# A change to a kernel

A Trainium2 kernel in raw Bass. Each change is traced through the code before it is run; then its result is given, and at the end why.

## The inputs

From the reference program:

~~~python
D_MODEL = 1024
BATCH = 1
SEQ = 1024
DEPTH = 2
HEAD_DIM = 64
N_MIXERS = 2
A_Q_HEADS = 16
A_KV_HEADS = 4
A_HALF_WINDOW = 128
B_GROUPS = ((128, 1), (512, 4), (2048, 16))
B_Q_HEADS = 8
B_KV_HEADS = 2
D_FF = -(-8 * D_MODEL // (3 * 256)) * 256
A_QKV = (A_Q_HEADS + 2 * A_KV_HEADS) * HEAD_DIM
B_QKV = len(B_GROUPS) * (B_Q_HEADS + 2 * B_KV_HEADS) * HEAD_DIM
A_OUT = A_Q_HEADS * HEAD_DIM
B_OUT = B_Q_HEADS * HEAD_DIM
N_A_LAYERS = (DEPTH + 1) // 2
N_B_LAYERS = DEPTH // 2
RMS_EPS = 1e-6
NEG = -1e30
DEPTH_2 = 1
MIX_WIDTH = D_MODEL
SSM_WIDTH = MIX_WIDTH // 2
CONV_WIDTH = MIX_WIDTH - SSM_WIDTH
SSM_GROUP = 16
SSM_N_GROUPS = SSM_WIDTH // SSM_GROUP
SSM_STATE = 64
CONV_HEAD_DIM = 64
CONV_N_HEADS = CONV_WIDTH // CONV_HEAD_DIM
CONV_K = 3
DT_MIN = 0.001
DT_MAX = 0.1
EPS = 1e-6
IN_COLS = 2 * SSM_WIDTH + 4 * CONV_WIDTH
_drawn_inputs = setup_inputs
def setup_inputs(seed=0):
    out = dict(first_inputs(seed))
    for name, value in second_inputs(seed + 1).items():
        if name != "x":
            out[name + "_2"] = value
    return out
def setup_inputs(seed=0):
    import zlib
    import numpy as np
    out = dict(_drawn_inputs(seed))
    spreads = {}
    factors = {'norm_mix': 4.277,
     'a_sink': 62.376,
     'norm_gain_2': 3.372,
     'ssm_a_re_2': 64.0,
     'ssm_a_im_2': 49.672,
     'ssm_log_dt_2': 51.712,
     'ssm_b_re_2': 64.0,
     'ssm_b_im_2': 64.0,
     'ssm_c_re_2': 64.0,
     'ssm_c_im_2': 64.0,
     'ssm_d_2': 3.426,
     'b_glu_2': 200.0,
     'final_norm_gain_2': 23.882}
    for name, (base, spread) in spreads.items():
        noise = np.random.default_rng([zlib.crc32(name.encode()), seed]).standard_normal(out[name].shape)
        drawn = base * np.exp(spread * noise) if base else spread * noise
        out[name] = jnp.asarray(drawn.astype(out[name].dtype))
    for name, factor in factors.items():
        out[name] = (out[name] * factor).astype(out[name].dtype)
    return out
~~~

## The kernel

This version passes the check below. Parts that the changes do not touch are left out, as marked.

~~~python
from contextlib import ExitStack
import concourse.bass as bass
import numpy as np
from concourse import mybir
F32 = mybir.dt.float32
F32R = mybir.dt.float32r
ALU = mybir.AluOpType
ACT = mybir.ActivationFunctionType
P = 128
D = 1024
S = 1024
KC = D // P
ST = S // P
# ... lines 14 to 24 left out
TB = 8
NB = S // TB
# ... lines 27 to 32 left out
        self.first = first
# ... lines 34 to 49 left out
class Ledger:
    def __init__(self):
        self.used, self.freed, self.of = [0] * 4, [0] * 4, {}
    def add(self, name, d, frees=1, readies=1):
        self.used[d] += readies
        self.of[name] = (d, self.used[d], self.freed[d])
        self.freed[d] += frees
    def block(self, name, counts, frees):
        self.of[name] = (list(self.used), list(self.freed))
        self.used = [a + b for a, b in zip(self.used, counts)]
        self.freed = [a + b for a, b in zip(self.freed, frees)]
class Stream:
    def __init__(self):
        self.last, self.dmas, self.of = [None] * 3, [0] * 3, {}
    def add(self, name, s, last, dmas=1):
        self.dmas[s] += dmas
        self.of[name] = (s, self.last[s], 16 * self.dmas[s])
        self.last[s] = last
    def block(self, name, counts, lasts):
        self.of[name] = (list(self.last), list(self.dmas))
        self.last = list(lasts)
        self.dmas = [a + n for a, n in zip(self.dmas, counts)]
STEPS = FF // P
# ... lines 73 to 78 stand in the diff
               "S4": ("A12", "S2", ALU.subtract, "P3"), "S1": ("A21", "A22", ALU.add, "P5")}
LAST_READER = {"A11": "S3", "A12": "S4", "S3": "S2", "S2": "S4"}
LAST_PLACES = ((2, 3, 0, 2, 3, 0, 2, 3), (2, 3, 0, 1, 2, 3, 2, 3))
KEPT = ("P1", "P7", "P3", "P6")
ADDED = ("X0", "Y1", "X1", "Y0")
# ... lines 84 to 89 stand in the diff
SQUARES_B = 12288
SQUARES_A = 20480
HALVES = (0, 2, 1, 3)
# ... lines 93 to 97 left out
def bank_use(bank, what, u):
    return len(BANK_USES[bank]) * u + BANK_USES[bank].index(what)
# ... lines 100 to 103 left out
def units():
    a, b = slopes(16), slopes(24)
    out = [Unit(0, j, 0, 1, 3, -P, 0, a[4 * j:4 * j + 4]) for j in range(4)]
    for g, dil in enumerate((1, 4, 16)):
# ... lines 108 to 203 left out
def two_blocks_kernel(nc, x, x_rows, c, ada_tiles, columns, ffn_w_in, ffn_w_out, a_tiles, a_w_out, a_sink,
# ... lines 205 to 207 left out
    ACC, WTS = plan_accumulators(), plan_weights()
    ctx = ExitStack()
    with ctx:
# ... lines 211 to 214 left out
        with ExitStack() as parts:
            def part(name, shape):
                return parts.enter_context(nc.sbuf_tensor(name, shape, F32R))
# ... lines 218 to 232 left out
        ones = sb("ones", [P, 1])
        vec = sb("vec", [P, 176])
        mod = sb("mod", [P, 2, 48])
        gain = sb("gain", [P, NORMS, KC])
# ... lines 237 to 265 left out
        for u, lay in ((3, LAY[0]), (9, LAY[1])):
            width = P * UNITS[u].chunks
            lay["third"] = hT[:, 0:2, :].rearrange("p k t -> p (k t)")[:, 0:4 * width].rearrange("p (h w) -> p h w", h=4)
# ... lines 269 to 286 left out
        rows_at = {(what, g): ROWS_AT + ROWS * (2 * g + i) for g in range(3) for i, what in enumerate(("near", "length"))}
# ... lines 288 to 302 left out
        token_raw = {name: quarter(arena[:, at:at + 2048]) for name, at in (("T1", 0), ("T2", 2048), ("T3", 4096), ("T4", 24576))}
        token_low = {"T1": quarter(flat(hid_low)[:, 0:2048]), "T2": quarter(flat(hid_low)[:, 2048:4096]),
                     "T3": quarter(flat(hid_high)[:, 0:2048]), "T4": quarter(t4_parts[:, 0, :])}
        token_high = {"T1": quarter(flat(hid_high)[:, 2048:4096]), "T2": quarter(gate_place[:, :, :].rearrange("p m t -> p (m t)")),
                      "T3": quarter(w_high_flat[:, 0:2048]), "T4": quarter(t4_parts[:, 1, :])}
        part_at = {"A11": (1, 0), "A12": (1, 512), "A21": (1, 1024), "A22": (1, 1536),
                   "S1": (2, 0), "S2": (2, 512), "S3": (2, 1024), "S4": (2, 1536)}
        part_raw = {name: wpair[d][:, at:at + 512] for name, (d, at) in part_at.items()}
# ... lines 311 to 316 stand in the diff
        hid_low_at = [h_low[:, 2 * b:2 * b + 2, HALF:S] for b in range(2)] + [quarter(flat(hid_high)[:, 0:1024])]
        hid_high_at = [hT_high[:, 2:4, HALF:S]] * 2 + [quarter(w_high_flat[:, 0:1024])]
        bank = {"a": psum[:, 3072:3584], "b": psum[:, 3584:4096], "c": psum[:, 2048:2560], "e": psum[:, 2560:3072]}
# ... lines 320 to 328 left out
        squares_b = arena[:, SQUARES_B:SQUARES_B + 8192].rearrange("p (k t) -> p k t", t=S)
        squares_a = arena[:, SQUARES_A:SQUARES_A + 8192].rearrange("p (k t) -> p k t", t=S)
# ... lines 331 to 336 left out
        cpow = cp_.rearrange("p (r c j h) -> p r c j h", r=2, c=NP, j=TB + 1)
# ... lines 338 to 346 left out
        u_blk = h_flat[:, 0:4096].rearrange("p (g i h) -> p i g h", g=NG, i=TB)
        uT = h_flat[:, 4096:8192].rearrange("p (g b) -> p g b", g=NG)
        turned = h_flat[:, 0:4096].rearrange("p (r c b) -> p r c b", r=2, c=NP)
        y_blk = h_flat[:, 4096:8192].rearrange("p (j f) -> p j f", j=TB)
        s_prev = win_.rearrange("p (r c b) -> p r c b", r=2, c=NP)
        bpow = zs_.rearrange("p (r c i h) -> p r c i h", r=2, c=NP, i=TB)
        by_lag = [t_[at:at + GC, 0:2048].rearrange("p (g j h) -> p g j h", g=NP, j=TB) for at in (0, 32)]
# ... lines 354 to 426 left out
        part_high_ready = sem("part_high_ready")
        part_split = sem("part_split")
        first_done = sem("first_done")
# ... lines 430 to 442 left out
        token_high_ready = sem("token_high_ready")
# ... lines 444 to 462 left out
        sum_a = sem("sum_a")
        sum_b = sem("sum_b")
# ... lines 465 to 487 left out
        def acc_number(name):
            return ACC[name][:2]
# ... lines 490 to 495 stand in the diff
        def combined_number(f, s, name):
            return 4 * s + (84 * f + COMBINED.index(name) - 3)
        def kept_number(f, s, name):
            return 4 * s + (84 * f + KEPT.index(name) - 3)
        def added_number(f, s, name):
            return 4 * s + (84 * f + ADDED.index(name) - 3)
        def read_by(last):
            if last[0] == "downs":
                return down_done, KC * STEPS * (last[1] + 1)
            if last[0] == "product":
                return product_done, product_number(last[1], STEPS - 1, last[2])
            if last[0] in ("kv", "q0", "q1"):
                return proj_ready[1], bank_use(1, last[0] + "1", last[1]) + 1
            if last[0] == "u step":
                return u_step, last[1] + 1
            d, number = acc_number(last)
            return acc_ready[d], number
# ... lines 513 to 515 left out
        def first_place(what, half):
            at = S * ("kv", "q0", "q1").index(what) + HALF * half
# ... lines 518 to 531 left out
        def s_place(t):
# ... lines 533 to 536 left out
            return lay["s"][:, n - 1] if n else lay["third"]
# ... lines 538 to 548 left out
        def as_f32(ap):
            return ap.bitcast(F32)
# ... lines 551 to 557 left out
        def _(sp):
            def into(name):
                s, last, _ = WTS[name]
                if last:
                    done, number = read_by(last)
                    sp.wait_ge(done, number)
# ... lines 564 to 570 left out
            def load_mix(what, u):
                w, landed = into((what, u))
                tiles, first = (a_tiles, 0) if u < 4 else (b_tiles, 4)
# ... lines 574 to 582 stand in the diff
                                 wout_rows[f][:, bass.ds(s, 1), HALF * h:HALF * h + HALF]).then_inc(down_landed[h], 16)
                def step(s, first=False, last=None):
                    if not last:
                        if not first:
                            sp.wait_ge(combined, combined_number(f, s, "S1"))
                            part("A21", s + 1)
# ... lines 589 to 591 left out
                    if not last:
                        sp.wait_ge(product_done, product_number(f, s, "P1"))
                        part("A11", s, ahead=1)
                        sp.wait_ge(product_done, product_number(f, s, "P2"))
                        part("A12", s + 1)
                        if first:
                            sp.wait_ge(combined, combined_number(f, s, "S1"))
                            part("A21", s + 1)
                        sp.wait_ge(part_split, operand_number(f, s, OPERANDS, "A22"))
                        part("A22", s + 1)
# ... lines 602 to 607 left out
                done, number = read_by(lasts[1])
                sp.wait_ge(done, number)
                for name in FIRST_TURN:
                    part(name, 0)
                done, number = read_by(lasts[0])
# ... lines 613 to 624 stand in the diff
                        step(2 * i + (2 + b))
                step(STEPS - 2)
                step(STEPS - 1, last=following)
# ... lines 628 to 645 left out
            done, number = read_by(("q1", 3))
            sp.wait_ge(done, number)
# ... lines 648 to 662 left out
            done, number = read_by(("q1", 9))
            sp.wait_ge(done, number)
# ... lines 665 to 685 left out
            done, number = read_by(("u", 3))
            sp.wait_ge(done, number)
# ... lines 688 to 693 left out
            d, number = acc_number(("y", 3))
            sp.wait_ge(acc_ready[d], number)
            sp.dma_start(x_early, x_kept[:, 0:4, :]).then_inc(x_back, 16)
            load_out(4)
            d, number = acc_number(("y^T", 3))
            sp.wait_ge(acc_ready[d], number)
# ... lines 700 to 712 left out
        def _(pool):
# ... lines 714 to 721 left out
            nc.gpsimd.memset(ones[:, :], 1.0).then_inc(const_ready, 1)
# ... lines 723 to 766 left out
            def first_tokens(f):
                def token(name, x, y, k):
                    nc.gpsimd.tensor_tensor(token_raw[name][:, k, :], token_raw[x][:, k, :], token_raw[y][:, k, :], ALU.subtract).then_inc(token_made, 1)
                def third(k):
                    pool.wait_ge(shifted, KC * (2 * f + 1) + k + 5)
                    token("T3", "T2", "T3", k)
                def second(k):
                    pool.wait_ge(token_made, TOKEN_PIECES * f + 8)
                    token("T2", "T2", "T1", k)
                def combine(name, s=1):
# ... lines 777 to 780 left out
                        else:
                            pool.wait_ge(combined, combined_number(f, s, v))
                    if s > 1:
# ... lines 784 to 799 stand in the diff
                second(2)
                second(3)
                combine("S1")
# ... lines 803 to 841 left out
            for r, (b_ap, c_ap) in enumerate(((ssm_b_re_2, ssm_c_re_2), (ssm_b_im_2, ssm_c_im_2))):
# ... lines 843 to 948 left out
        def _(pe):
            def take(name):
                d, number, freed = ACC[name]
# ... lines 952 to 1014 left out
            def tile_of(name, k):
                pe.wait_ge(tile_split, SPLITS.index(name) + 1)
# ... lines 1017 to 1085 left out
            def turn(t):
# ... lines 1087 to 1179 left out
            def feed(l, f):
# ... lines 1181 to 1183 left out
                def first_step():
# ... lines 1185 to 1187 left out
                    for k in range(KC):
                        pe.wait_ge(h_ready, KC * (2 * l + 1) + k + 1)
                        names = ("A11", "A21") if k < 4 else ("A12", "A22")
                        pe.wait_ge(part_split, first_number(f, names[1]))
# ... lines 1192 to 1195 left out
                        if k % 4 == 3:
                            mm.then_inc(first_done, 1)
                def product(s, name, operand, dst, high_of, low_of, start=True):
                    pe.wait_ge(part_split, operand_number(f, s, OPERANDS, operand))
# ... lines 1200 to 1294 left out
            def alpha(m, g):
                turn, place = 3 * m + g, alpha_place(m, g)
# ... lines 1297 to 1302 left out
                if turn > 1:
                    pe.wait_ge(alpha_read, turn - 1)
                for n, q in enumerate((0, 2, 1, 3)):
                    if n > 1:
                        pe.wait_ge(pick_step, 4 * turn + n - 1)
                    part, dst = slice(32 * q, 32 * q + 32), place[:, 256 * q:256 * q + 256]
                    nc.tensor.matmul(dst, pick_exact[part, m, :], share_high[part, g, :], start=True, stop=False, tile_position=(32 * q, 0))
                    nc.tensor.matmul(dst, pick_exact[part, m, :], share_low[part, g, :], start=False, stop=True,
# ... lines 1311 to 1323 left out
            def alphas(turns):
                for turn in turns:
                    alpha(turn // 3, turn % 3)
# ... lines 1327 to 1358 left out
            for j, n in CONVS[2:]:
                project_h(("conv", j, n))
                if (j, n) == (0, 2):
# ... lines 1362 to 1370 stand in the diff
                    pe.wait_ge(rstd_ready, 5)
                    for i in range(TB):
# ... lines 1373 to 1382 left out
            def lag_pair(d, k, r):
                for q in range(2):
                    rows, cc = slice(NS * q, NS * q + NS), 4 * d + k
                    mm = nc.tensor.matmul(acc[2 + d % 2][0:GC, HALF * q + P * k:HALF * q + P * k + P], bpow[rows, r, cc, TB - 1, :],
                                          cpow[rows, r, cc, 0:TB, :], start=r == 0, stop=r == 1)
# ... lines 1388 to 1414 left out
            for n in range(4):
                high, low = tile_of(("u", n), 2)
                pairs = [(k, d) for k in (2 * n, 2 * n + 1) for d in range(4)]
                for k, d in pairs if n < 3 else sorted(pairs, key=lambda kd: kd[1]):
                    if k == 0:
                        take(("u", d))
                    for i in range(2):
                        dst, at = acc[d][:, HALF * i:HALF * i + HALF], slice(2 * d + i, S, TB)
# ... lines 1423 to 1479 left out
            pe.wait_ge(lag_landed, 2 * 16 * TB)
# ... lines 1481 to 1497 left out
            for e in range(4):
# ... lines 1499 to 1501 left out
                split_products(dst, HALVES, lambda k: high[:, k, cols], lambda k: low[:, k, cols], lambda k: yT_high[k], lambda k: yT_low[k],
                               (lambda k: pe.wait_ge(turned_split, HALVES.index(k) + 1)) if e == 0 else None).then_inc(ready, 1)
# ... lines 1504 to 1544 left out
        def _(act):
            def ready(name):
                d, number = ACC[name][:2]
                act.wait_ge(acc_ready[d], number)
# ... lines 1549 to 1552 left out
            def copy(dst, name, src=None, scale=1.0):
                a = ready(name)
                nc.scalar.activation(dst, a if src is None else src(a), ACT.Copy, scale=scale).then_inc(acc_free[ACC[name][0]], 1)
            def norm(n, wait_chunk, between=None):
# ... lines 1557 to 1573 left out
                for k in range(KC):
# ... lines 1575 to 1578 left out
                    if n in (1, 3):
                        if k >= 4:
                            nc.scalar.activation(token_raw["T4"][:, k - 4, :], whole[:, k, 0:HALF], ACT.Identity, bias=shift)
                        ins = nc.scalar.activation(token_raw["T3" if k < 4 else "T2"][:, k % 4, :], whole[:, k, HALF:S], ACT.Identity, bias=shift)
                    ins.then_inc(shifted, 1)
            def first_highs(f):
                d, number = acc_number(("wo", f, KC - 1))
                act.wait_ge(acc_ready[d], number)
                for name in FIRST_TURN:
                    act.wait_ge(part_landed[name], 16 * (STEPS * f + 1))
                    nc.scalar.activation(part_high[name], part_raw[name], ACT.Copy).then_inc(part_high_ready, 1)
                down_highs(f, 0, 0)
            def down_highs(f, s, h):
# ... lines 1592 to 1600 stand in the diff
                            else:
# ... lines 1602 to 1608 stand in the diff
                def hidden_high(s, b, first=False):
                    act.wait_ge(hid_made, 2 * s + (2 * STEPS * f + 2))
                    if not first and b < 2:
                        act.wait_ge(down_done, 8 * s + 176 * f)
                    nc.scalar.activation(hid_high_at[b], hid_raw[b], ACT.Copy).then_inc(hid_high_made, 1)
# ... lines 1614 to 1617 left out
                def keep(s, name, dst, src):
                    act.wait_ge(product_done, product_number(f, s, name))
                    nc.scalar.activation(dst, src, ACT.Copy).then_inc(product_kept, 1)
                def second_step():
                    keep(1, "P1", gate_half[:, 0, :], bank["a"])
                    down_highs(f, 0, 1)
                    token("T2")
                    high(1, "S1")
                    high(1, "A22", first=True)
                    high(2, "A11")
                    gate(1, "X0")
                    high(2, "A12")
                    keep(1, "P7", hid_raw[1][:, 1, :], bank["e"])
                    keep(1, "P3", gate_half[:, 1, :], bank["c"])
                    token("T4")
                    keep(1, "P6", hid_raw[1][:, 0, :], bank["a"])
                    high(2, "S3")
# ... lines 1635 to 1637 left out
                    high(2, "S2")
                    high(2, "S4")
                    high(2, "S1")
                    high(2, "A22")
                def step(s, b, last=False):
                    keep(s, "P1", gate_half[:, 0, :], bank["a"])
                    down_highs(f, s - 1, 1)
                    if not last:
                        high(s + 1, "A11")
                    gate(s, "X0")
                    if not last:
                        high(s + 1, "A12")
                    keep(s, "P7", hid_raw[b][:, 1, :], bank["e"])
                    if not last:
                        high(s + 1, "S3")
                    keep(s, "P3", gate_half[:, 1, :], bank["c"])
                    keep(s, "P6", hid_raw[b][:, 0, :], bank["a"])
                    if not last:
                        high(s + 1, "S2")
                        high(s + 1, "S4")
# ... lines 1658 to 1660 left out
                        last()
                    else:
                        high(s + 1, "S1")
# ... lines 1664 to 1678 stand in the diff
                    for b in range(2):
                        step(2 * i + (2 + b), b)
                step(STEPS - 2, 0)
                step(STEPS - 1, 2, last=following)
                down_highs(f, STEPS - 1, 1)
            def tile_highs(name):
# ... lines 1685 to 1687 left out
                nc.scalar.activation(high, whole, ACT.Copy).then_inc(tile_high, 1)
            def queries(u, m, half):
# ... lines 1690 to 1692 left out
                nc.scalar.activation(half_of(LAY[a.layer]["q"][:, u % 2, m, :], half, a.dil), by_dilation(src, a.dil), ACT.Copy,
# ... lines 1694 to 1707 left out
            def turned_copy(t):
# ... lines 1709 to 1713 left out
                nc.scalar.activation(LAY[UNITS[u].layer]["pt"][:, t % 2, 0:cols], psum[:, 2048:2048 + cols], ACT.Copy).then_inc(pt_read, 1)
# ... lines 1715 to 1741 left out
            def o_highs(layer, k):
                nc.scalar.activation(o_high[layer][k], LAY[layer]["oT"][:, k, :], ACT.Copy).then_inc(o_high_ready, 1)
# ... lines 1744 to 1757 left out
            for t in range(4):
                nc.scalar.activation(scaled_ident[:, t, :], ident[:, :], ACT.Copy, scale=rst[:, 0, 4, t:t + 1]).then_inc(scaled_ready, 1)
            for k in range(KC):
                act.wait_ge(gg_ready, k + 1)
                a = ready(("xn", k))
                nc.scalar.activation(xT[:, k, :], a, ACT.Identity, bias=mod[:, 0, k:k + 1], scale=gain[:, 0, k:k + 1]).then_inc(
                    acc_free[ACC[("xn", k)][0]], 1)
                copied(("xn", k))
                nc.scalar.activation(hT_high[:, k, :], xT[:, k, :], ACT.Copy).then_inc(shifted, 1)
# ... lines 1767 to 1783 left out
            for g in range(3):
                act.wait_ge(share_ready, g + 1)
                nc.scalar.activation(share_high[:, g], share[:, g], ACT.Copy).then_inc(share_high_ready, 1)
            for m in range(4):
                act.wait_ge(mixed, m + 1)
                nc.scalar.activation(o_high[1][m], LAY[1]["oT"][:, m, :], ACT.Copy).then_inc(o_high_ready, 1)
# ... lines 1790 to 1793 left out
            for k in range(KC):
                ffn_done(1, k)
                nc.scalar.activation(hT_high[:, k, :], xT[:, k, :], ACT.Copy, scale=gain[:, 5, k:k + 1]).then_inc(gained, 1)
                nc.scalar.activation(squares_a[:, k, :], xT[:, k, :], ACT.Square).then_inc(sq_a, 1)
# ... lines 1798 to 1809 left out
            for j in range(4):
# ... lines 1811 to 1813 left out
                nc.scalar.activation(conv_y, conv_v[:, 0:S], ACT.Copy, scale=vec[:, CONV_W + j:CONV_W + j + 1]).then_inc(conv_tap, 1)
# ... lines 1815 to 1826 left out
            def y_highs(n):
                v = y_conv[:, n, :] if n < 4 else y_ssm[:, n - 4, :]
                nc.scalar.activation(y_high[n], v, ACT.Copy).then_inc(y_high_ready, 1)
# ... lines 1830 to 1836 left out
            for d in range(4):
                nc.scalar.activation(u_blk[:, 2 * d], ready(("u", d))[:, 0:HALF].rearrange("p (g h) -> p g h", g=NG),
                                     ACT.Copy, scale=r_token[:, 2 * d:2 * d + 1]).then_inc(acc_free[d], 1)
# ... lines 1840 to 1850 left out
            def turned_highs(f):
                copied(("y^T", f))
                nc.scalar.activation(yT_high[f], yT[:, f, :], ACT.Copy).then_inc(turned_high, 1)
# ... lines 1854 to 1878 left out
            for n, m in enumerate(OUT_TURN):
                copied(("out", m))
                if m < KC - 1:
                    nc.scalar.activation(x_gained[m], x_last[m], ACT.Copy, scale=vec[:, GAINS + 48 + m:GAINS + 49 + m]).then_inc(gained_last, 1)
# ... lines 1883 to 1891 left out
        def _(dve):
# ... lines 1893 to 1897 left out
            def ready(name):
                d, number = ACC[name][:2]
                dve.wait_ge(acc_ready[d], number)
# ... lines 1901 to 1906 left out
            def copy(dst, name, src=None):
                a = ready(name)
                nc.vector.tensor_copy(dst, a if src is None else src(a)).then_inc(free(name), 1)
# ... lines 1910 to 1924 left out
            def sum_squares(n, k):
                if k > 0:
# ... lines 1927 to 1930 left out
                    total = squared(n, 0)[:, rows]
                    nc.vector.tensor_tensor(total, total, squared(n, k)[:, rows], ALU.add).then_inc(squares_summed, 1)
            def last_product(l, g):
                k, n = KC - 1, 1 + 2 * l
                d, number, _ = ACC[("wo", l, k)]
                for h in range(2):
                    rows = slice(HALF * h, HALF * h + HALF)
                    dve.wait_ge(acc_ready[d], number - 1 + h)
# ... lines 1939 to 1941 left out
                    else:
# ... lines 1943 to 1946 left out
                        total = squared(n, 0)[:, rows]
                        nc.vector.tensor_tensor(total, total, squared(n, k)[:, rows], ALU.add).then_inc(half_summed, 1)
# ... lines 1949 to 1955 left out
            def deviations(n):
                if n == 2:
                    copy(sums_kept, ("norm sum", 2), lambda a: a[:, 0:256])
                    a = ready(("norm tokens", 2))[:, 0:256].rearrange("p (h q r) -> p q h r", h=2, q=4)[:, :, :, 0]
                    total = var[:, n, :].rearrange("p (q h) -> p q h", h=2)
                else:
                    sum_squares(n, KC - 1)
                    total, a = var[:, n, :], ready(("norm sum", n))[:, 0:ST]
                nc.vector.tensor_scalar(total, a, 1.0 / D, EPS, ALU.mult, ALU.add).then_inc(acc_free[3], 1)
# ... lines 1965 to 1975 left out
            def normalise(n):
# ... lines 1977 to 1981 left out
                if n < 4:
                    l, at = n // 2, 24 * (n % 2) + 8
                    after(nc.vector.scalar_tensor_tensor(gain[:, n, :], mod[:, l, at:at + 8], 1.0, g, ALU.add, ALU.mult))
                else:
                    after(nc.vector.tensor_copy(gain[:, n, :], g))
                spread = ready(("norm spread", n))
                def low(k):
                    dve.wait_ge(shifted, KC * n + k + 1)
                    if n == 2:
                        dve.wait_ge(x_stored, 16 * KC)
                    if n in (1, 3) and k < 4:
                        dve.wait_ge(token_made, TOKEN_PIECES * (n // 2) + k + 1)
                    at = 24 * (n % 2) + k
                    v, shift = (h_whole if n % 2 else h_whole_mix)[:, k, :], mod[:, n // 2, at:at + 1]
                    nc.vector.scalar_tensor_tensor((h_low if n % 2 else h_low_mix)[:, k, :], v, shift, as_f32(hT_high[:, k, :]), ALU.add, ALU.subtract).then_inc(h_ready, 1)
                for k in range(KC):
                    dst = h_whole if n % 2 else h_whole_mix
                    nc.vector.scalar_tensor_tensor(dst[:, k, :], xT[:, k, :], gain[:, n, k:k + 1], spread, ALU.mult, ALU.mult).then_inc(scaled, 1)
# ... lines 2000 to 2006 left out
            def first_lows(f, names):
                for name in names:
# ... lines 2009 to 2019 stand in the diff
                        if v in RAW:
                            dve.wait_ge(part_landed[v], 16 * s + 16 * (STEPS * f + 1))
                        else:
                            dve.wait_ge(combined, combined_number(f, s, v))
                    dve.wait_ge(product_done, product_number(f, s - 1, freeing))
                    nc.vector.tensor_tensor(part_raw[name], part_raw[x], part_raw[y], op).then_inc(combined, 1)
# ... lines 2026 to 2033 stand in the diff
                    nc.vector.tensor_tensor(down_low[h], down_raw[h], as_f32(down_high[h]), ALU.subtract).then_inc(down_split, 1)
                def hidden_low(s, b):
                    dve.wait_ge(hid_high_made, s + (STEPS * f + 1))
                    nc.vector.tensor_tensor(hid_low_at[b], hid_raw[b], as_f32(hid_high_at[b]), ALU.subtract).then_inc(hid_parts, 1)
                def add_down(s, m, src=None):
                    dve.wait_ge(down_done, 8 * s + (176 * f + m + 1))
                    nc.vector.scalar_tensor_tensor(xT[:, m, :], acc[m % 2] if src is None else src, mod[:, l, 40 + m:41 + m], xT[:, m, :], ALU.mult, ALU.add).then_inc(down_added, 1)
# ... lines 2041 to 2047 left out
                def second_step():
                    add_down(0, 0)
                    low(1, "S4")
                    down_lows(0, 1)
                    low(1, "S2")
                    dve.wait_ge(product_kept, kept_number(f, 1, "P1"))
# ... lines 2054 to 2066 stand in the diff
                    add(1, "Y1", hid_raw[1][:, 1, :], hid_raw[1][:, 1, :], bank["a"], "P5")
                    add(1, "X1", gate_half[:, 1, :], gate_half[:, 1, :], bank["a"], "P5")
                    add_down(0, 5)
# ... lines 2070 to 2075 left out
                    low(2, "A12")
# ... lines 2077 to 2079 left out
                    low(2, "S3")
                def step(s, b, last=False):
                    low(s, "S4")
                    down_lows(s - 1, 1)
                    add_down(s - 1, 0)
                    low(s, "S2")
# ... lines 2086 to 2088 left out
                    low(s, "S1")
                    low(s, "A22")
                    if not last:
                        combine(s + 1, "S3")
                        low(s + 1, "A11")
                    add_down(s - 1, 2)
                    add_down(s - 1, 3)
                    if not last:
                        combine(s + 1, "S2")
                        combine(s + 1, "S4")
                        low(s + 1, "A12")
# ... lines 2100 to 2103 left out
                    if not last:
                        combine(s + 1, "S1")
                        low(s + 1, "S3")
# ... lines 2107 to 2116 left out
                    add_down(s - 1, 6)
                    add_down(s - 1, 7)
# ... lines 2119 to 2133 stand in the diff
                        step(2 * i + (2 + b), b)
                step(STEPS - 2, 0)
                if l == 1:
                    first, second = (vec[:, GAINS + 8 * n:GAINS + 8 * n + 8] for n in (4, 5))
                    nc.vector.tensor_tensor(gain[:, 4, :], first, first, ALU.mult)
                    nc.vector.tensor_tensor(gain[:, 5, :], first, second, ALU.mult).then_inc(gg_ready, 1)
# ... lines 2140 to 2198 left out
            def normalised(t):
# ... lines 2200 to 2204 left out
                total = stat_l[:, ti, :]
                if a.layer == 0:
                    total = stat_s[:, t, 2, :]
# ... lines 2208 to 2293 left out
            def nearest():
# ... lines 2295 to 2297 left out
                nc.vector.tensor_tensor(share, share, of_groups(near), ALU.subtract).then_inc(share_diff, 1)
            def o_lows(layer, k):
                dve.wait_ge(o_high_ready, KC * layer + k + 1)
                nc.vector.tensor_tensor(o_low[layer][k], LAY[layer]["oT"][:, k, :], as_f32(o_high[layer][k]), ALU.subtract).then_inc(o_split, 1)
# ... lines 2302 to 2305 left out
            def gained_low(k):
                dve.wait_ge(sq_a, k + 1)
                dve.wait_ge(x_spilled[k], 16)
                nc.vector.scalar_tensor_tensor(h_low_mix[:, k, :], xT[:, k, :], gain[:, 5, k:k + 1], as_f32(hT_high[:, k, :]),
                                               ALU.mult, ALU.subtract).then_inc(h2_ready, 1)
            def tile_lows(name):
                whole, high, low = tile_parts(name)
                dve.wait_ge(tile_high, SPLITS.index(name) + 1)
                nc.vector.tensor_tensor(low, whole, as_f32(high), ALU.subtract).then_inc(tile_split, 1)
# ... lines 2315 to 2325 left out
            def first_low(k):
                dve.wait_ge(shifted, k + 1)
                nc.vector.tensor_tensor(h_low_mix[:, k, :], xT[:, k, :], as_f32(hT_high[:, k, :]), ALU.subtract).then_inc(h_ready, 1)
# ... lines 2329 to 2372 left out
            for g in range(3):
                dve.wait_ge(share_high_ready, g + 1)
                nc.vector.tensor_tensor(share_low[:, g], share[:, g], as_f32(share_high[:, g]), ALU.subtract).then_inc(share_split, 1)
# ... lines 2376 to 2401 left out
            norm(3)
            feed(1, 1)
# ... lines 2404 to 2419 stand in the diff
            sums = ready(("stats",))
            nc.vector.tensor_scalar(var[:, 4, :], sums[:, 0:ST], 1.0 / D, EPS, ALU.mult, ALU.add)
# ... lines 2422 to 2434 left out
            nc.vector.tensor_copy(r_tile.rearrange("p (b i) -> p i b", i=TB), spread.rearrange("p (i b) -> p i b", i=TB)).then_inc(acc_free[3], 1)
# ... lines 2436 to 2496 left out
            def y_lows(n):
                dve.wait_ge(y_high_ready, n + 1)
                v = y_conv[:, n, :] if n < 4 else y_ssm[:, n - 4, :]
                nc.vector.tensor_tensor(y_low[n], v, as_f32(y_high[n]), ALU.subtract).then_inc(y_split, 1)
# ... lines 2501 to 2512 left out
            dve.wait_ge(lag_landed, 2 * 16 * TB)
# ... lines 2514 to 2549 left out
            def turned_lows(n, f):
                dve.wait_ge(turned_high, n + 1)
                nc.vector.tensor_tensor(yT_low[f], yT[:, f, :], as_f32(yT_high[f]), ALU.subtract).then_inc(turned_split, 1)
# ... lines 2553 to 2633 left out
~~~

## The check

Each version is built for the chip and then run in the instruction-level simulator with its race detector on. The run must end, and the outputs must be finite and agree with the reference within bounds. A version can fail by a data race, a semaphore race, a deadlock, NaN or inf, wrong values, a read of memory that it has not written, or a refusal by the build. The simulator fills memory that was never written with NaN and refuses most reads of bytes that still belong to an earlier tile.

## Change 1, to the kernel above

~~~diff
--- before.py
+++ after.py
@@ -73,6 +73,8 @@
 PRODUCTS = ("P1", "P2", "P7", "P3", "P6", "P5", "P4")
 OPERANDS = ("A11", "A12", "S3", "S4", "S2", "S1", "A22")
 HIGH_TURN = ("A11", "A12", "S3", "S2", "S4", "S1", "A22")
+FIRST_OPERANDS = ("A11", "S3", "A12", "S4", "S2", "S1", "A22")
+FIRST_HIGH_TURN = ("A11", "S3", "S2", "A12", "S4", "S1", "A22")
 COMBINED = ("S3", "S2", "S4", "S1")
 FIRST_TURN = ("A11", "A21", "A12", "A22")
 WEIGHT_SUMS = {"S3": ("A11", "A21", ALU.subtract, "P7"), "S2": ("A22", "S3", ALU.subtract, "P6"),
@@ -84,6 +86,7 @@
 RAW = ("A11", "A12", "A21", "A22")
 NORMS = 7
 TOKEN_PIECES = 13
+TOKEN_TURN = ("T3", "T1", "T2", "T4")
 TOKEN_AT = {"T1": 4, "T3": 8, "T2": 12, "T4": 13}
 SSM_LOADS = 20
 STATS_AT = 27520
@@ -311,6 +314,7 @@
         part_low = {name: w_low[d][:, at:at + 512] for name, (d, at) in part_at.items()}
         part_low["A22"] = w_high_flat[:, 5632:6144]
         part_high = {name: w_high_flat[:, 2048 + 512 * n:2560 + 512 * n] for n, name in enumerate(("A11", "A12", "S1", "A22", "S2", "S3", "S4"))}
+        early_raw = part_raw["S4"]
         part_low["A21"], part_high["A21"] = part_low["S1"], part_high["S1"]
         gate_half = hT[:, 0:2, HALF:S]
         hid_raw = [h_whole[:, 2 * b:2 * b + 2, HALF:S] for b in range(2)] + [quarter(arena[:, 4096:5120])]
@@ -490,6 +494,8 @@
         def product_number(f, s, name):
             return 7 * s + (147 * f + PRODUCTS.index(name) - 6)
         def operand_number(f, s, turn, name):
+            if isinstance(s, int) and s == 1:
+                turn = FIRST_OPERANDS if turn is OPERANDS else FIRST_HIGH_TURN
             return 7 * s + (151 * f + turn.index(name) - 2)
         def first_number(f, name):
             return 151 * f + FIRST_TURN.index(name) + 1
@@ -574,9 +580,9 @@
                 sp.dma_start(w[:, 0:1024], tiles[3 * (u - first) + ("kv", "q0", "q1").index(what)]).then_inc(landed, 16)
             def load_steps(f, following):
                 lasts, _ = WTS[("ffn", f)]
-                def part(name, s, ahead=0):
+                def part(name, s, ahead=0, place=None):
                     row, col = RAW.index(name) % 2, RAW.index(name) // 2
-                    sp.dma_start(part_raw[name].rearrange("p (k n) -> p k n", k=4),
+                    sp.dma_start((part_raw[name] if place is None else place).rearrange("p (k n) -> p k n", k=4),
                                  win_rows[f][:, 4 * row:4 * row + 4, bass.ds(P * s + (FF * col + P * ahead), P)]).then_inc(part_landed[name], 16)
                 def down(h, s):
                     sp.dma_start(down_raw[h].rearrange("p (f n) -> p f n", f=1),
@@ -613,12 +619,14 @@
                 sp.wait_ge(done, number)
                 for h in range(2):
                     down(h, 0)
+                done, number = read_by(lasts[2])
+                sp.wait_ge(done, number)
+                part("A12", 1, place=early_raw)
                 for name in ("A21", "A22"):
                     sp.wait_ge(part_split, first_number(f, name))
                     part(name, 1)
-                for n, name in enumerate(("A11", "A12")):
-                    sp.wait_ge(first_done, 2 * f + n + 1)
-                    part(name, 1)
+                sp.wait_ge(first_done, 2 * f + 1)
+                part("A11", 1)
                 step(1, first=True)
                 with sp.Fori(0, (STEPS - 4) // 2) as i:
                     for b in range(2):
@@ -784,16 +792,17 @@
                         pool.wait_ge(product_done, product_number(f, s - 1, freeing))
                     elif name == "S1":
                         pool.wait_ge(first_done, 2 * f + 2)
+                    elif name == "S4":
+                        pool.wait_ge(part_split, operand_number(f, 1, OPERANDS, "A12"))
+                        x = "S4"
                     nc.gpsimd.tensor_tensor(part_raw[name], part_raw[x], part_raw[y], op).then_inc(combined, 1)
                 for k in range(4):
                     pool.wait_ge(scaled, KC * 2 * f + k + 1)
                     nc.gpsimd.tensor_tensor(token_raw["T1"][:, k, :], h_whole[:, k, HALF:S], h_whole[:, k, 0:HALF], ALU.subtract).then_inc(token_made, 1)
-                third(0)
+                for k in range(4):
+                    third(k)
                 combine("S3")
-                third(1)
                 combine("S2")
-                third(2)
-                third(3)
                 second(0)
                 second(1)
                 combine("S4")
@@ -1362,9 +1371,9 @@
                     dst, ready = take(("stats",))
                     pe.wait_ge(sum_a, KC - 1)
                     pe.wait_ge(sum_b, KC)
-                    for a, sq in enumerate((squares_a[:, 0, :], squares_b[:, 0, :])):
+                    for a, sq in enumerate((squares_a[:, 1, :], squares_b[:, 1, :])):
                         for i in range(TB):
-                            mm = nc.tensor.matmul(dst[:, TB * a + i:TB * a + i + 1], sq[:, i::TB], ones[:, :], start=True, stop=True)
+                            mm = nc.tensor.matmul(dst[:, TB * a + i:TB * a + i + 1], sq[:, P * i:P * i + P], ones[:, :], start=True, stop=True)
                     mm.then_inc(ready, 1)
                 if (j, n) == (1, 0):
                     dst, ready = take(("r spread",))
@@ -1592,9 +1601,11 @@
                 act.wait_ge(down_landed[h], 16 * s + 16 * (STEPS * f + 1))
                 nc.scalar.activation(down_high[h], down_raw[h], ACT.Copy).then_inc(down_high_ready, 1)
             def feed(f, following):
-                def high(s, name, first=False):
+                def high(s, name, first=False, raw=None):
                     if name in RAW:
                         act.wait_ge(part_landed[name], 16 * s + 16 * (STEPS * f + 1))
+                        if raw is not None:
+                            act.wait_ge(first_done, 2 * f + 2)
                         if name == "A22":
                             if first:
                                 act.wait_ge(first_done, 2 * f + 2)
@@ -1602,7 +1613,7 @@
                                 act.wait_ge(product_done, product_number(f, s - 1, "P4"))
                     else:
                         act.wait_ge(combined, combined_number(f, s, name))
-                    nc.scalar.activation(part_high[name], part_raw[name], ACT.Copy).then_inc(part_high_ready, 1)
+                    nc.scalar.activation(part_high[name], part_raw[name] if raw is None else raw, ACT.Copy).then_inc(part_high_ready, 1)
                 def token(name):
                     act.wait_ge(token_made, TOKEN_PIECES * f + TOKEN_AT[name])
                     nc.scalar.activation(token_high[name], token_raw[name], ACT.Copy).then_inc(token_high_ready, 1)
@@ -1664,15 +1675,14 @@
                         high(s + 1, "A22")
                     hidden_high(s, b)
                 high(1, "A11")
-                token("T1")
-                act.wait_ge(first_done, 2 * f + 2)
+                token("T3")
+                high(1, "S3")
+                high(1, "S2")
+                high(1, "A12", raw=early_raw)
                 for t in range(2):
                     nc.scalar.activation(gate_half[:, t, :], acc[0][:, HALF * t:HALF * t + HALF], ACT.Silu).then_inc(gate_ready, 1)
                 hidden_high(0, 0, first=True)
-                high(1, "A12")
-                high(1, "S3")
-                token("T3")
-                high(1, "S2")
+                token("T1")
                 high(1, "S4")
                 second_step()
                 with act.Fori(0, (STEPS - 4) // 2) as i:
@@ -2009,11 +2019,11 @@
                     dve.wait_ge(part_high_ready, first_number(f, name))
                     nc.vector.tensor_tensor(part_low[name], part_raw[name], as_f32(part_high[name]), ALU.subtract).then_inc(part_split, 1)
             def feed(l, f):
-                def low(s, name):
+                def low(s, name, raw=None):
                     dve.wait_ge(part_high_ready, operand_number(f, s, HIGH_TURN, name))
-                    if name in LAST_READER:
+                    if name in LAST_READER and raw is None:
                         dve.wait_ge(combined, combined_number(f, s, LAST_READER[name]))
-                    nc.vector.tensor_tensor(part_low[name], part_raw[name], as_f32(part_high[name]), ALU.subtract).then_inc(part_split, 1)
+                    nc.vector.tensor_tensor(part_low[name], part_raw[name] if raw is None else raw, as_f32(part_high[name]), ALU.subtract).then_inc(part_split, 1)
                 def combine(s, name):
                     x, y, op, freeing = WEIGHT_SUMS[name]
                     for v in (x, y):
@@ -2026,8 +2036,8 @@
                 def fourth_token():
                     dve.wait_ge(token_made, TOKEN_PIECES * f + TOKEN_AT["T2"])
                     nc.vector.tensor_tensor(token_raw["T4"], token_raw["T4"], token_raw["T2"], ALU.subtract).then_inc(token_made, 1)
-                def token_lows(n, name):
-                    dve.wait_ge(token_high_ready, 4 * f + n + 1)
+                def token_lows(name):
+                    dve.wait_ge(token_high_ready, 4 * f + TOKEN_TURN.index(name) + 1)
                     nc.vector.tensor_tensor(token_low[name], token_raw[name], as_f32(token_high[name]), ALU.subtract).then_inc(token_split, 1)
                 def down_lows(s, h):
                     dve.wait_ge(down_high_ready, 2 * s + (2 * STEPS * f + h + 1))
@@ -2054,13 +2064,13 @@
                     add(1, "X0", gate_half[:, 0, :], gate_half[:, 0, :], bank["b"], "P2")
                     add_down(0, 1)
                     fourth_token()
-                    token_lows(2, "T2")
+                    token_lows("T2")
                     low(1, "S1")
                     add_down(0, 2)
-                    token_lows(0, "T1")
+                    token_lows("T1")
                     low(1, "A22")
                     add_down(0, 3)
-                    token_lows(3, "T4")
+                    token_lows("T4")
                     low(2, "A11")
                     add_down(0, 4)
                     dve.wait_ge(product_kept, kept_number(f, 1, "P3"))
@@ -2119,15 +2129,15 @@
                     if not last:
                         hidden_low(s, b)
                 low(1, "A11")
+                token_lows("T3")
+                low(1, "S3")
+                low(1, "A12", raw=early_raw)
                 for t in range(2):
                     dve.wait_ge(gate_ready, 2 * STEPS * f + t + 1)
                     dve.wait_ge(first_done, 2 * f + 2)
                     nc.vector.tensor_tensor(hid_raw[0][:, t, :], gate_half[:, t, :], acc[1][:, HALF * t:HALF * t + HALF], ALU.mult).then_inc(hid_made, 1)
-                low(1, "A12")
                 down_lows(0, 0)
                 hidden_low(0, 0)
-                token_lows(1, "T3")
-                low(1, "S3")
                 second_step()
                 with dve.Fori(0, (STEPS - 4) // 2) as i:
                     for b in range(2):
@@ -2404,16 +2414,24 @@
             for k in range(3, KC):
                 gained_low(k)
             tile_lows(LAST_SPLITS[2])
-            for k in range(KC):
-                total, weight = squares_b[:, 0, :], gain[:, 4, k:k + 1]
-                if k == 0:
-                    nc.vector.tensor_scalar(total, squares_a[:, 0, :], weight, None, ALU.mult).then_inc(sum_b, 1)
-                else:
-                    dve.wait_ge(sum_b, k)
-                    nc.vector.scalar_tensor_tensor(total, squares_a[:, k, :], weight, total, ALU.mult, ALU.add).then_inc(sum_b, 1)
-                    if k > 1:
-                        dve.wait_ge(sum_a, k - 1)
-                    nc.vector.tensor_tensor(squares_a[:, 0, :], squares_a[:, 0, :], squares_a[:, k, :], ALU.add).then_inc(sum_a, 1)
+            def blocks(ap):
+                return ap.rearrange("p (b i) -> p b i", i=TB)
+            def block_rows(ap):
+                return ap.rearrange("p (i b) -> p b i", i=TB)
+            def weighted(k, dst, of):
+                dve.wait_ge(sum_b, k)
+                nc.vector.scalar_tensor_tensor(dst, of(squares_a[:, k, :]), gain[:, 4, k:k + 1], of(squares_b[:, 0, :]),
+                                               ALU.mult, ALU.add).then_inc(sum_b, 1)
+            def plain(k, dst, of):
+                if k > 1:
+                    dve.wait_ge(sum_a, k - 1)
+                nc.vector.tensor_tensor(dst, of(squares_a[:, 0, :]), of(squares_a[:, k, :]), ALU.add).then_inc(sum_a, 1)
+            nc.vector.tensor_scalar(squares_b[:, 0, :], squares_a[:, 0, :], gain[:, 4, 0:1], None, ALU.mult).then_inc(sum_b, 1)
+            for k in range(1, KC - 1):
+                weighted(k, squares_b[:, 0, :], lambda ap: ap)
+                plain(k, squares_a[:, 0, :], lambda ap: ap)
+            weighted(KC - 1, block_rows(squares_b[:, 1, :]), blocks)
+            plain(KC - 1, block_rows(squares_a[:, 1, :]), blocks)
             tile_lows(LAST_SPLITS[3])
             dve.wait_ge(den_ready, 1)
             nc.vector.reciprocal(inv, den).then_inc(inv_ready, 1)
~~~

### Trace

1. Hunks in order.
 - FIRST_OPERANDS, FIRST_HIGH_TURN: new part_split and part_high_ready orders for step 1. TOKEN_TURN: new token_high_ready order.
 - `early_raw`: alias of `part_raw["S4"]`, wpair[2] columns 1536:2048.
 - `operand_number`: picks the new turns for the integer s == 1.
 - SP: `part(..., place)`; a wait on `lasts[2]`; step 1's A12 is issued early into `early_raw`; A11 keeps its first_done wait.
 - Pool: all `third` pieces move ahead of S3; S4 waits part_split and is computed in place.
 - PE: the stats matmuls read row 1 of the squares, contiguously.
 - ACT: `high(raw=)`, new prologue order.
 - DVE: `low(raw=)`, `token_lows` by TOKEN_TURN, new prologue order, last sums written permuted into row 1.

2. Do the counts of the new orders match? `operand_number(f, 1, ...)` is 151f + 5 + index, after the four first_number counts. DVE now runs low A11, S3, A12, then in `second_step` S4, S2, S1, A22: counts 5 to 11, which is FIRST_OPERANDS. ACT runs high A11, S3, S2, A12, S4, then S1, A22: FIRST_HIGH_TURN. Inside Fori, s is not a Python int; `STEPS - 2` and s = 2 are not 1, so they keep the old turns. Index 6 is A22 in both, so SP's wait for A22 is unchanged. The counts agree.

3. Token counts: ACT runs T3, T1, then T2 and T4 in `second_step`, giving 4f+1 to 4f+4 as TOKEN_TURN says. DVE's token_split order is T3, T2, T1, T4 both before and after, so PE's unseen waits on that count keep their meaning. On Pool, T1 makes token_made 1 to 4, `third` 5 to 8, `second` 9 to 12, DVE 13; TOKEN_AT still fits.

4. Is the early place safe in data? S4's raw slot is in wpair[2]; SP now waits `read_by(lasts[2])`, the stream's last reader, before the write. ACT reads `early_raw` after `part_landed["A12"]` at 16(STEPS·f + 2) and also first_done 2f+2. That second wait protects part_high["A12"], which the first step's matmuls read. DVE's low of A12 follows part_high_ready, so it follows first_done too, and writes part_low["A12"] after PE has finished with it. Pool's S4 waits part_split 151f+7, which is that very low, before overwriting `early_raw` in place with A12 − S2. The in-place values are right: `x = "S4"` names the bytes that hold A12.

5. Does dropping the LAST_READER wait for A12 expose anything? The low goes to part_low["A12"] while Pool's S4 reads `early_raw`, not the A12 slot. The wait would even have closed a cycle, since S4 now waits on this low. Its omission is correct.

6. Deadlock? ACT high S3 and S2 need Pool's S3 = A11 − A21 and S2 = A22 − S3. Those need A21 and A22 (part_split 2 and 4) and A11 (first_done 2f+1). PE's first step needs h_ready and the first four splits. DVE's low A11 needs combined S3, low S3 needs S2; neither waits on a gate. ACT's hidden_high(0,0) waits hid_made, which DVE makes after low A12, already past ACT's high A12. Pool's S4 then goes, and ACT high S4 follows. No cycle appears.

7. What ordered the two A12 loads before? The removed SP line `sp.wait_ge(first_done, 2 * f + n + 1)` with n = 1 preceded step 1's A12. first_done 2f+2 follows PE's matmuls on A12 step 0, hence its split, hence ACT's wait on its landing. So the old second A12 DMA could not start before the first had landed and been observed. The new position needs its own ordering.

8. Trace SP at f = 0 now. After `lasts[1]`, `for name in FIRST_TURN: part(name, 0)` issues A11, A21, A12, A22, each with its own `part_landed` and +16. Then comes the wait on `lasts[0]`, `down(0,0)`, `down(1,0)`, the wait on `lasts[2]`, and `part("A12", 1, place=early_raw)`, again +16 on `part_landed["A12"]`. No wait between looks at part_landed["A12"], part_split or first_done. `lasts` are readers of the weights before this FFN, recorded in the plan before its block; none consumes A12 of step 0.

9. Who waits on the value in between? ACT's first_highs: `act.wait_ge(part_landed[name], 16 * (STEPS * f + 1))`, at f = 0 a wait for 16. Suppose the first A12 DMA has posted 10 of its 16 engine increments and the second has posted 6: the semaphore reads 16, and ACT converts a partly landed tile. The Trainium skill's DMA page, under why a DMA increments by 16, describes this arithmetic: two DMAs in flight sharing one semaphore can satisfy the earlier wait, and it asks for one semaphore per in-flight slot.

10. Does issue order on SP's queue save it? The same page says that completion is not FIFO per issuing engine. Different destinations (wpair[1] and wpair[2]) do not help, as only the count is shared. Could the ACT wait be ordered before the second issue some other way? `first_highs` runs after the last "wo" product, while SP's `lasts[2]` wait is at most on an earlier reader or such a product; it never follows ACT's 16-wait. So the increments of the second DMA are unordered with the wait for the first. The same holds at f = 1 with 16(STEPS + 1).

11. Are A21, A22 and A11 touched by this? A21 and A22 of step 1 still wait `part_split, first_number(f, name)`, which follows ACT's landing wait. A11 waits first_done 2f+1. Only A12 lost its guard.

12. Moved tokens: T3's high goes to w_high_flat 0:2048, free of the part_high pieces that start at 2048; first_highs already waited the last wo. T3's low goes to the lower half of hid_high, whose alias lines are left out; no claim rests on them.

13. Stats: sum_b reaches 8 (1 + 6 + 1), sum_a 7, as PE waits KC and KC − 1. `block_rows` writes offset 128i + b from source 8b + i, so `sq[:, P*i:P*i+P]` equals the old `sq[:, i::TB]`. squares_a row 1 is overwritten only after sum_b 7 and sum_a 6, past both its k = 1 readers. The values hold.

14. Weighing: counts, in-place S4, lock order and stats all close. The early A12 DMA shares `part_landed["A12"]` with a DMA not known to have landed, and ACT's wait for 16 can be met by either. That ordering is missing on every schedule, though the wrong data would appear only on some. The forecast is a semaphore race at that wait in the first FFN.

Verdict before the run: it fails with a semaphore race (chance of passing: 19 in 100).

### Result

The version failed with a semaphore race.

~~~text
SemaphoreRace: Activation (I-11442) waits for semaphore $186 part_landed_A12 >= 16, which can be met by SP (I-117) (incremented it to 16) and also by SP (I-123) (incremented it to 32): on hardware the wait may pass after either.
~~~

## Trying a fix

Steps 7 to 10 of the trace found it. SP (I-117) is step 0's A12 load, raising part_landed_A12 to 16; SP (I-123) is the early load, raising it to 32. While the two loads share `part_landed["A12"]`, Activation's wait for 16 in `first_highs` needs the second load ordered after that wait, or after the first has landed.

~~~diff
--- before.py
+++ after.py
@@ -622,4 +622,5 @@
                 done, number = read_by(lasts[2])
                 sp.wait_ge(done, number)
+                sp.wait_ge(part_landed["A12"], 16 * (STEPS * f + 1))
                 part("A12", 1, place=early_raw)
                 for name in ("A21", "A22"):
~~~

SP now issues the early load only after all 16 increments that the wait in `first_highs` counts, in both feeds, so the later increments cannot stand in for them. The new wait needs only a load that SP has already issued, so it closes no cycle. No count or place changes. What remains is a fault hidden behind the first, likely in aliases on left-out lines, such as T3's low or row 1 of `squares_b`. Chance of passing: 82 in 100.

The patched version passed the check.

The run confirms that the added wait cures the race within this check; the patched version was not run on a chip. The wait follows the 16 increments that `first_highs` counts and keeps the early place. It gives up overlap between the two A12 loads and holds back SP's next loads until step 0's A12 has landed. Landing first is not the only order that would serve: the early load could instead be ordered after the wait in `first_highs` itself. By the same rule a separate semaphore for the early load, with the later waits recounted, would also do. The suspected alias faults did not show.

## Why change 1 failed

An increment that a wait for a count did not count is safe when it is ordered after the wait, or after the increments that the wait counted. Before the change, `sp.wait_ge(first_done, 2 * f + n + 1)` at n = 1 gave the first order, through PE's use of A12. The Trainium skill's DMA page says why a chip could be harmed: each engine posts its +1 as it finishes, so two loads in flight can fill the count together.

The trace in hindsight. The forecast was right, by the true cause. Steps 7 to 10 hold on the removed guard, the shared semaphore and the missing order. Step 5 holds: Pool's S4 reads `early_raw`, and so does this low, for which S4 waits before it overwrites those bytes. The patched version keeps the new orders, the in-place S4 and the permuted sums, so within this check its pass bears out what steps 2, 4, 6 and 13 claim for them. Step 3's claim about PE's token waits and step 12's T3 aliases rest on left-out lines.

To carry over. When a DMA is issued earlier, check that it is still ordered after the consumer's wait for the previous DMA on the same semaphore, or after that DMA's full completion, even where the destinations differ.
